# A change to a kernel

A Trainium2 kernel in Tile for eight cores. Each change is traced through the code before it is run; then its result is given, and at the end why.

## The inputs

From the reference program:

~~~python
D_MODEL = 2048
BATCH = 1
SEQ = 256
DEPTH = 1
CHUNK = 64
Q_BLOCK = 128
D_CONV = D_MODEL // 2
D_ATTN = D_MODEL - D_CONV
N_HEADS = 8
HEAD_DIM = D_ATTN // N_HEADS // 2
V_DIM = 2 * HEAD_DIM
CONV_WIDTH = 31
N_GROUPS = 4
EXPERTS_PER_GROUP = 8
N_EXPERTS = N_GROUPS * EXPERTS_PER_GROUP
TOP_K = 2
D_EXPERT = 512
D_Q = N_HEADS * 2 * HEAD_DIM
D_V = N_HEADS * V_DIM
D_IN = 2 * D_CONV + 2 * D_Q + D_V
EPS = 1e-6
kernel_name = "hymba_conformer_diffattn_hiermoe_block"
_drawn_inputs = setup_float32
def setup_float32(seed: int = 0) -> dict:
    key = jax.random.key(0)
    ks = jax.random.split(key, 24)
    nrm = lambda k, shape, s: jax.random.normal(k, shape, jnp.float32) * s
    L = DEPTH
    return {
        "x": nrm(ks[0], (BATCH, SEQ, D_MODEL), 1.0),
        "norm1_g": 1.0 + nrm(ks[1], (L, D_MODEL), 0.02),
        "w_in": nrm(ks[2], (L, D_MODEL, D_IN), D_MODEL ** -0.5),
        "conv_dw_kernel": nrm(ks[3], (L, CONV_WIDTH, D_CONV), CONV_WIDTH ** -0.5),
        "conv_dw_bias": nrm(ks[4], (L, D_CONV), 0.02),
        "conv_ln_g": 1.0 + nrm(ks[5], (L, D_CONV), 0.02),
        "conv_ln_b": nrm(ks[6], (L, D_CONV), 0.02),
        "q_norm_g": 1.0 + nrm(ks[7], (L, 2, HEAD_DIM), 0.02),
        "k_norm_g": 1.0 + nrm(ks[8], (L, 2, HEAD_DIM), 0.02),
        "lambda_q1": nrm(ks[9], (L, HEAD_DIM), 0.1),
        "lambda_k1": nrm(ks[10], (L, HEAD_DIM), 0.1),
        "lambda_q2": nrm(ks[11], (L, HEAD_DIM), 0.1),
        "lambda_k2": nrm(ks[12], (L, HEAD_DIM), 0.1),
        "subln_g": 1.0 + nrm(ks[13], (L, V_DIM), 0.02),
        "w_out": nrm(ks[14], (L, D_CONV + D_V, D_MODEL), (D_CONV + D_V) ** -0.5),
        "norm2_g": 1.0 + nrm(ks[15], (L, D_MODEL), 0.02),
        "w_group": nrm(ks[16], (L, D_MODEL, N_GROUPS), D_MODEL ** -0.5),
        "b_group": nrm(ks[17], (L, N_GROUPS), 0.01),
        "w_router": nrm(ks[18], (L, N_GROUPS, D_MODEL, EXPERTS_PER_GROUP), D_MODEL ** -0.5),
        "b_router": nrm(ks[19], (L, N_GROUPS, EXPERTS_PER_GROUP), 0.01),
        "w_gate": nrm(ks[20], (L, N_EXPERTS, D_MODEL, D_EXPERT), D_MODEL ** -0.5),
        "w_up": nrm(ks[21], (L, N_EXPERTS, D_MODEL, D_EXPERT), D_MODEL ** -0.5),
        "w_down": nrm(ks[22], (L, N_EXPERTS, D_EXPERT, D_MODEL), D_EXPERT ** -0.5),
    }
def setup_float32(seed=0):
    import zlib
    import numpy as np
    out = dict(_drawn_inputs(seed))
    spreads = {}
    factors = {'conv_ln_g': 7.878,
     'lambda_q1': 2.862,
     'lambda_k1': 4.396,
     'b_group': 26.112,
     'b_router': 15.378,
     'conv_ln_b': 6.842,
     'q_norm_g': 5.19,
     'k_norm_g': 4.46,
     'lambda_k2': 3.823,
     'subln_g': 7.346,
     'norm2_g': 3.041}
    for name, (base, spread) in spreads.items():
        noise = np.random.default_rng([zlib.crc32(name.encode()), seed]).standard_normal(out[name].shape)
        drawn = base * np.exp(spread * noise) if base else spread * noise
        out[name] = __import__('jax').numpy.asarray(drawn.astype(out[name].dtype))
    for name, factor in factors.items():
        out[name] = (out[name] * factor).astype(out[name].dtype)
    return out
def setup_inputs():
    return {k: jnp.asarray(v).astype(jnp.bfloat16) for k, v in setup_float32(0).items()}
~~~

## The kernel

This version passes the check below. Parts that the changes do not touch are left out, as marked.

~~~python
import concourse.bass as bass
from concourse import mybir
ALL = ("core_a", "core_b", "hbm")
BF = mybir.dt.bfloat16
F16 = mybir.dt.float16
F32 = mybir.dt.float32
OP = mybir.AluOpType
AF = mybir.ActivationFunctionType
AX = mybir.AxisListType
EPS = 1e-6
LAM0 = 0.2
# ... lines 12 to 17 stand in the diff
        "conv_dw_bias": (None, ALL),
        "conv_ln_g": (None, ALL),
        "conv_ln_b": (None, ALL),
        "w_out": (None, None, ALL),
        "norm2_g": (None, ALL),
        "w_group": (None, ALL, None),
        "w_router": (None, None, ALL, None),
        "w_gate": (None, ALL, None, None),
        "w_up": (None, ALL, None, None),
        "w_down": (None, None, None, ALL),
    }
def kernel(tc, ins, outs):
    nc = tc.nc
    V, S, G, T = nc.vector, nc.scalar, nc.gpsimd, nc.tensor
    out = outs[0]
    def allgather(every, mine, pattern="R p f -> S p R f"):
        with tc.collective(replica_groups=GROUPS, shared_outs=[every], sems=1) as cc:
            (recv,) = cc.sems
# ... lines 36 to 42 stand in the diff
        tc.psum_pool(name="psC", bufs=1) as ps_acc,
    ):
        def bank(name, dt=F32, n=512):
# ... lines 46 to 53 stand in the diff
        onesf = keep.tile([128, 128], F32, name="onesf")
        mhalf = keep.tile([128, 8], F32, name="mhalf")
        tri = keep.tile([128, 128], F16, name="tri")
# ... lines 57 to 159 stand in the diff
                            o = xp[:, kk * 256 + t * 128 : kk * 256 + (t + 1) * 128]
                            T.matmul(o, x[:, t, k * 128 : (k + 1) * 128], dhi[:, t, :], start=True, stop=False)
                            T.matmul(o, x[:, t, k * 128 : (k + 1) * 128], dlo[:, t, :], start=False, stop=True)
                    for kk in range(2):
# ... lines 164 to 210 stand in the diff
                    V.tensor_scalar(out=qss[:, t, :], in0=qss[:, t, :], scalar1=1.0 / 64, scalar2=EPS, op0=OP.mult, op1=OP.add)
                    G.tensor_tensor(out=qrs[:, t, :], in0=qss[:, t, :], in1=mhalf[:, 0:4], op=OP.pow)
                    S.copy(out=vt[:, t, :], in_=pq[t][:, 256:384])
                    V.tensor_tensor(out=qk[:, t, :], in0=pq[t][:, 0:256], in1=gqk[:], op=OP.mult)
                    V.tensor_tensor(
                        out=qk[:, t, :].rearrange("p (a b) -> p a b", b=64),
                        in0=qk[:, t, :].rearrange("p (a b) -> p a b", b=64),
# ... lines 218 to 225 stand in the diff
                    for s in range(2):
                        T.transpose(pqk[:, s * 256 + t * 128 : s * 256 + (t + 1) * 128], qk[:, t, s * 128 : (s + 1) * 128], identf[:])
# ... lines 228 to 244 stand in the diff
                        T.matmul(ps_s[t][:, r * n : (r + 1) * n], qT[:, r, t * 128 : (t + 1) * 128], kT[:, 0:n], start=True, stop=False)
                        T.matmul(ps_s[t][:, r * n : (r + 1) * n], mq[:], mk[:, 256 - n : 256], start=False, stop=True)
                    V.tensor_reduce(out=nm[:, t, :], in_=ps_s[t][:].rearrange("p (r n) -> p r n", r=2), axis=AX.X, op=OP.max, negate=True)
                    for r in range(2):
                        S.activation(out=pr[t][:, r, :], in_=ps_s[t][:, r * n : (r + 1) * n], func=AF.Exp, bias=nm[:, t, r : r + 1], accum_out=se[:, t, r : r + 1])
                    V.reciprocal(out=se[:, t, :], in_=se[:, t, :])
                    V.tensor_tensor(out=se[:, t, 1:2], in0=se[:, t, 1:2], in1=nlam[:], op=OP.mult)
                    V.tensor_scalar(out=pr[t][:, 0, :], in0=pr[t][:, 0, :], scalar1=se[:, t, 0:1], scalar2=None, op0=OP.mult)
                    V.scalar_tensor_tensor(out=am[t][:], in0=pr[t][:, 1, :], scalar=se[:, t, 1:2], in1=pr[t][:, 0, :], op0=OP.mult, op1=OP.add)
                pat = tbank("pat", F16, 384)
# ... lines 255 to 269 stand in the diff
                G.tensor_tensor(out=ors[:], in0=oss[:], in1=mhalf[:, 0:2], op=OP.pow)
                pot = tbank("pot", F16, 256)
# ... lines 272 to 349 stand in the diff
            G.tensor_tensor(out=rs2[:], in0=v2[:], in1=mhalf[:, 0:2], op=OP.pow)
            lg = lp.tile([128, 2, 36], F32, name="lg")
            for t in range(2):
                V.scalar_tensor_tensor(out=lg[:, t, :], in0=L[:, t, 0:36], scalar=rs2[:, t : t + 1], in1=rb[:], op0=OP.mult, op1=OP.add)
            gm = lp.tile([128, 2], F32, name="gm")
            V.tensor_reduce(out=gm[:], in_=lg[:, :, 0:4], axis=AX.X, op=OP.max)
            gd = lp.tile([128, 2, 4], F32, name="gd")
            V.tensor_tensor(out=gd[:], in0=lg[:, :, 0:4], in1=gm[:].unsqueeze(2).to_broadcast([128, 2, 4]), op=OP.subtract)
            ge = lp.tile([128, 2, 4], F32, name="ge")
            S.activation(out=ge[:], in_=gd[:], func=AF.Exp)
            gs = lp.tile([128, 2], F32, name="gs")
            V.tensor_reduce(out=gs[:], in_=ge[:], axis=AX.X, op=OP.add)
            pen = lp.tile([128, 2, 4], F32, name="pen")
# ... lines 363 to 385 left out
            ppos = tbank("ppos", n=64)
            T.matmul(ppos[:, 0:32], tri[:], sel[:, 0, :], start=True, stop=True)
            T.matmul(ppos[:, 32:64], tri[:], sel[:, 1, :], start=True, stop=False)
            T.matmul(ppos[:, 32:64], onesh[:], sel[:, 0, :], start=False, stop=True)
            pcb = lp.tile([128, 2, 2, 32], F32, name="pcb")
            V.scalar_tensor_tensor(out=pcb[:, :, 0, :], in0=ppos[:].rearrange("p (t c) -> p t c", t=2), scalar=1.0, in1=sel[:], op0=OP.add, op1=OP.mult)
            V.tensor_scalar(out=pcb[:, :, 0, :], in0=pcb[:, :, 0, :], scalar1=-1.0, scalar2=None, op0=OP.add)
            for t in range(2):
                V.scalar_tensor_tensor(out=pcb[:, t, 1, :], in0=ex[:, t, 0:32], scalar=den[:, t : t + 1], in1=sel[:, t, :], op0=OP.mult, op1=OP.mult)
            pown = lp.tile([128, 2, 4], F32, name="pown")
            V.tensor_copy(out=pown[:], in_=pcb[:, :, 0, bass.ds(pid_v * 4, 4)])
            pg = lp.tile([128, 2, 4, C], F16, name="pg")
            for t in range(2):
                for e in range(4):
                    V.tensor_scalar(out=pg[:, t, e, :], in0=iota_s[:], scalar1=pown[:, t, e : e + 1], scalar2=rs2[:, t : t + 1], op0=OP.is_equal, op1=OP.mult)
            tg = lp.tile([128, 16, 256], BF, name="tg")
            for k2 in range(8):
                pt_ = bank("ptg")
                for kk in range(2):
# ... lines 405 to 411 stand in the diff
                        )
                if k2 % 2:
# ... lines 414 to 425 stand in the diff
                T.transpose(ppc[0:64, t * 128 : (t + 1) * 128], pcb[:, t].rearrange("p a b -> p (a b)"), identf[:])
            S.copy(out=pcT[:], in_=ppc[0:64, :])
            sc = lp.tile([128, 16, 256], BF, name="sc")
# ... lines 429 to 451 stand in the diff
                            )
                S.activation(out=sg[:, e % 2, :], in_=pgu[:, 0:256], func=AF.Silu)
                V.tensor_tensor(out=hid[:, e, :], in0=sg[:, e % 2, :], in1=pgu[:, 256:512], op=OP.mult)
                allgather(hall[e][:], hid[:, e, :])
            def down(l):
                for i in range(4):
                    py = bank("py", n=256)
# ... lines 459 to 465 stand in the diff
                        V.tensor_copy(out=ysb[:, i, :], in_=py[:])
                    q = l * 4 + i
                    for t in range(2):
                        T.matmul(acc[t][:], sc[:, q, t * 128 : (t + 1) * 128], ysb[:, i, :], start=q == 0, stop=q == 15)
            gate_up(0)
            for i in range(16):
                build_sc(i)
            gate_up(1)
            gate_up(2)
            gate_up(3)
# ... lines 476 to 487 stand in the diff
~~~

## The check

Each version is built for the chip and then run in the instruction-level simulator with its race detector on. The run must end, and the outputs must be finite and agree with the reference within bounds. A version can fail by a data race, a semaphore race, a deadlock, NaN or inf, wrong values, a read of memory that it has not written, or a refusal by the build. The simulator fills memory that was never written with NaN and refuses most reads of bytes that still belong to an earlier tile. Tile gives a tile its slot at its first write; tiles of one tag take their slots in the order in which the code first writes them, while other ready work may be reordered; a deadlock over slots is found when the kernel is built.

## Change 1, to the kernel above

~~~diff
--- before.py
+++ after.py
@@ -12,6 +12,9 @@
 BIG = 1e30
 GROUPS = [list(range(8))]
 C = 64
+NL = 56
+NR = 16
+DEPTH = 4
 def input_shard_spec():
     return {
         "conv_dw_kernel": (None, None, ALL),
@@ -36,7 +39,7 @@
             inc = cc.remote_dma_broadcast_einops(every, mine, remote_sem=recv, repeat=pattern)
             cc.wait_inc(recv, inc, acquire=[every])
     with (
-        tc.sbuf_pool(name="wts", bufs=7) as wpool,
+        tc.sbuf_pool(name="wts", bufs=1) as wpool,
         tc.sbuf_pool(name="keep", bufs=1) as keep,
         tc.psum_pool(name="psA", bufs=2) as ps_tp,
         tc.psum_pool(name="psB", bufs=4) as ps_mm,
@@ -46,8 +49,6 @@
             return ps_mm.tile([128, n], dt, name=name, tag="mm")
         def tbank(name, dt=F32, n=512):
             return ps_tp.tile([128, n], dt, name=name, tag="tp")
-        pid_s = nc.sync.partition_id()
-        pid_v = nc.vector.partition_id()
         identf = keep.tile([128, 128], F32, name="identf")
         identh = keep.tile([128, 128], F16, name="identh")
         identb = keep.tile([128, 128], BF, name="identb")
@@ -57,103 +58,91 @@
         onesh = keep.tile([128, 128], F16, name="onesh")
         iota_s = keep.tile([128, C], F32, name="iota_s")
         iota_p = keep.tile([128, 1], F32, name="iota_p")
-        esel = keep.tile([64, 2, 16, 128], F16, name="esel")
-        wo = keep.tile([128, 16, 256], BF, name="wo")
         xs = keep.tile([128, 2, 256], BF, name="xs")
         h = keep.tile([128, 2, 256], F32, name="h")
         g2 = keep.tile([128, 256], BF, name="g2")
-        wrb = keep.tile([128, 2, 36], BF, name="wrb")
-        wr = keep.tile([128, 2, 36], F32, name="wr")
-        rbb = keep.tile([128, 36], BF, name="rbb")
         rb = keep.tile([128, 36], F32, name="rb")
-        with tc.sbuf_pool(name="early", bufs=1) as ep:
-            with tc.sbuf_pool(name="early1", bufs=1) as e1:
+        m2r = keep.tile([128, 2, 37], F32, name="m2r")
+        mine2 = keep.tile([128, 2, 256], BF, name="mine2")
+        with tc.sbuf_pool(name="ep", bufs=1) as ep:
+            wo = ep.tile([128, 16, 256], BF, name="wo")
+            with tc.sbuf_pool(name="early1", bufs=1, side="right") as e1:
                 x = e1.tile([128, 2, 2048], BF, name="x")
                 win = e1.tile([128, 16, 5, 128], BF, name="win")
+                xhi = e1.tile([128, 16, 256], F16, name="xhi")
+                xlo = e1.tile([128, 16, 256], F16, name="xlo")
+                for hf in range(2):
+                    for t in range(2):
+                        hs = slice(hf * 1024, hf * 1024 + 1024)
+                        nc.sync.dma_start(out=x[:, t, hs], in_=ins["x"][0, t * 128 : (t + 1) * 128, hs])
+                pid_s = nc.sync.partition_id()
                 wsrc = ins["w_in"][0].rearrange("(k p) c -> p k c", p=128)
-                for t in range(2):
-                    nc.sync.dma_start(out=x[:, t, :], in_=ins["x"][0, t * 128 : (t + 1) * 128, :])
-                for j in range(5):
+                for j in (2, 3, 4, 1, 0):
                     nc.sync.dma_start(out=win[:, :, j, :], in_=wsrc[:, :, bass.ds(pid_s * 128 + j * 1024, 128)])
-                nc.sync.dma_start(out=wo[:], in_=ins["w_out"][0].rearrange("(k p) c -> p k c", p=128))
-                prm = ep.tile([52, 128], BF, name="prm")
+                nc.sync.dma_start(
+                    out=xs[:], in_=ins["x"][0].rearrange("(t p) c -> p t c", p=128)[:, :, bass.ds(pid_s * 256, 256)]
+                )
+                wosrc = ins["w_out"][0].rearrange("(k p) c -> p k c", p=128)
+                for i in range(2):
+                    nc.sync.dma_start(out=wo[:, i * 8 : i * 8 + 8, :], in_=wosrc[:, i * 8 : i * 8 + 8, :])
+                pid_v = nc.vector.partition_id()
+                G.memset(onesf[:], 1.0)
+                G.affine_select(out=identf[:], in_=onesf[:], pattern=[[-1, 128]], compare_op=OP.is_equal, fill=0.0, base=0, channel_multiplier=1)
+                G.memset(mhalf[:], -0.5)
+                V.tensor_copy(out=identb[:], in_=identf[:])
+                V.tensor_copy(out=identh[:], in_=identf[:])
+                V.tensor_copy(out=onesh[:], in_=onesf[:])
+                warm = ep.tile([128, 1], F32, name="warm")
+                S.activation(out=warm[:], in_=onesf[:, 0:1], func=AF.Exp)
+                prm = ep.tile([54, 128], BF, name="prm")
                 G.dma_start(out=prm[0:16, :], in_=ins["norm1_g"][0].rearrange("(k c) -> k c", c=128))
                 G.dma_start(out=prm[16:47, :], in_=ins["conv_dw_kernel"][0])
                 G.dma_start(out=prm[47:48, :], in_=ins["conv_dw_bias"][:, :])
                 G.dma_start(out=prm[48:49, :], in_=ins["conv_ln_g"][:, :])
                 G.dma_start(out=prm[49:50, :], in_=ins["conv_ln_b"][:, :])
                 G.dma_start(out=prm[50:51, :], in_=ins["subln_g"][:, :])
-                G.dma_start(out=prm[51:52, :], in_=ins["subln_g"][:, :])
-                gqkb = ep.tile([128, 256], BF, name="gqkb")
-                nc.scalar.dma_start(out=gqkb[:, 0:128], in_=ins["q_norm_g"][0].flatten().partition_broadcast(128))
-                nc.scalar.dma_start(out=gqkb[:, 128:256], in_=ins["k_norm_g"][0].flatten().partition_broadcast(128))
-                lamb = ep.tile([128, 4, 64], BF, name="lamb")
-                for i, n in enumerate(("lambda_q1", "lambda_k1", "lambda_q2", "lambda_k2")):
-                    nc.scalar.dma_start(out=lamb[:, i, :], in_=ins[n][0].partition_broadcast(128))
-                nc.scalar.dma_start(out=g2[:], in_=ins["norm2_g"][0].partition_broadcast(128))
-                nc.scalar.dma_start(out=wrb[:, :, 0:4], in_=ins["w_group"][0].rearrange("(k p) c -> p k c", p=128))
-                for gi in range(4):
-                    nc.scalar.dma_start(
-                        out=wrb[:, :, 4 + 8 * gi : 12 + 8 * gi],
-                        in_=ins["w_router"][0, gi].rearrange("(k p) c -> p k c", p=128),
-                    )
-                nc.scalar.dma_start(out=rbb[:, 0:4], in_=ins["b_group"][0].partition_broadcast(128))
-                nc.scalar.dma_start(out=rbb[:, 4:36], in_=ins["b_router"][0].flatten().partition_broadcast(128))
-                nc.scalar.dma_start(
-                    out=xs[:], in_=ins["x"][0].rearrange("(t p) c -> p t c", p=128)[:, :, bass.ds(nc.scalar.partition_id() * 256, 256)]
-                )
-                G.memset(onesf[:], 1.0)
-                G.affine_select(out=identf[:], in_=onesf[:], pattern=[[-1, 128]], compare_op=OP.is_equal, fill=0.0, base=0, channel_multiplier=1)
-                V.tensor_copy(out=identh[:], in_=identf[:])
-                V.tensor_copy(out=identb[:], in_=identf[:])
-                G.memset(mhalf[:], -0.5)
-                V.tensor_copy(out=onesh[:], in_=onesf[:])
-                G.affine_select(out=tri[:], in_=onesh[:], pattern=[[1, 128]], compare_op=OP.is_gt, fill=0.0, base=0, channel_multiplier=-1)
-                G.iota(iota_s[:], pattern=[[1, C]], base=0, channel_multiplier=0, allow_small_or_imprecise_dtypes=True)
-                G.iota(iota_p[0:64, :], pattern=[[0, 1]], base=0, channel_multiplier=1, allow_small_or_imprecise_dtypes=True)
-                G.iota(iota_p[64:128, :], pattern=[[0, 1]], base=0, channel_multiplier=1, allow_small_or_imprecise_dtypes=True)
-                ss1 = ep.tile([128, 2], F32, name="ss1")
+                G.dma_start(out=prm[51:53, :], in_=ins["norm2_g"][0].rearrange("(k c) -> k c", c=128))
+                G.dma_start(out=prm[53:54, :], in_=ins["subln_g"][:, :])
+                ss1 = ep.tile([128, 2, 2], F32, name="ss1")
                 rs1 = ep.tile([128, 2], F32, name="rs1")
-                junk = e1.tile([128, 2048], BF, name="junk")
-                junk2 = e1.tile([128, 2048], BF, name="junk2")
-                S.activation(out=junk[:], in_=x[:, 0, :], func=AF.Square, accum_out=ss1[:, 0:1])
-                V.scalar_tensor_tensor(out=junk2[:], in0=x[:, 1, :], scalar=1.0, in1=x[:, 1, :], op0=OP.mult, op1=OP.mult, accum_out=ss1[:, 1:2])
-                V.tensor_scalar(out=ss1[:], in0=ss1[:], scalar1=1.0 / 2048, scalar2=EPS, op0=OP.mult, op1=OP.add)
-                G.tensor_tensor(out=rs1[:], in0=ss1[:], in1=mhalf[:, 0:2], op=OP.pow)
+                jA = xhi[:].rearrange("p k c -> p (k c)").bitcast(BF)
+                jV = xlo[:].rearrange("p k c -> p (k c)").bitcast(BF)
+                for hf in range(2):
+                    hs = slice(hf * 1024, hf * 1024 + 1024)
+                    S.activation(out=jA[:, hs], in_=x[:, 0, hs], func=AF.Square, accum_out=ss1[:, 0, hf : hf + 1])
+                    V.scalar_tensor_tensor(out=jV[:, hs], in0=x[:, 1, hs], scalar=1.0, in1=x[:, 1, hs], op0=OP.mult, op1=OP.mult, accum_out=ss1[:, 1, hf : hf + 1])
+                V.tensor_tensor(out=rs1[:], in0=ss1[:, :, 0], in1=ss1[:, :, 1], op=OP.add)
+                V.tensor_scalar(out=rs1[:], in0=rs1[:], scalar1=1.0 / 2048, scalar2=EPS, op0=OP.mult, op1=OP.add)
+                G.tensor_tensor(out=rs1[:], in0=rs1[:], in1=mhalf[:, 0:2], op=OP.pow)
                 dhi = ep.tile([128, 2, 128], BF, name="dhi")
                 dlo = ep.tile([128, 2, 128], BF, name="dlo")
                 for t in range(2):
                     V.tensor_scalar(out=dhi[:, t, :], in0=identf[:], scalar1=rs1[:, t : t + 1], scalar2=None, op0=OP.mult)
                     V.scalar_tensor_tensor(out=dlo[:, t, :], in0=identf[:], scalar=rs1[:, t : t + 1], in1=dhi[:, t, :], op0=OP.mult, op1=OP.subtract)
-                pps = tbank("pps", BF, 52)
-                T.transpose(pps[:], prm[:], identb[0:52, 0:52])
-                pt = ep.tile([128, 52], F32, name="pt")
+                pps = tbank("pps", BF, 54)
+                T.transpose(pps[:], prm[:], identb[0:54, 0:54])
+                pt = ep.tile([128, 54], F32, name="pt")
                 V.tensor_copy(out=pt[:], in_=pps[:])
-                lnh = ep.tile([128, 2], F32, name="lnh")
-                V.tensor_scalar(out=lnh[:], in0=pt[:, 48:50], scalar1=0.5, scalar2=None, op0=OP.mult)
-                sg8 = ep.tile([128, 1], F32, name="sg8")
-                V.tensor_scalar(out=sg8[:], in0=pt[:, 50:51], scalar1=1.0 - LAM0, scalar2=None, op0=OP.mult)
-                gqk = ep.tile([128, 256], F32, name="gqk")
-                V.tensor_scalar(out=gqk[:, 0:128], in0=gqkb[:, 0:128], scalar1=0.125, scalar2=None, op0=OP.mult)
-                V.tensor_copy(out=gqk[:, 128:256], in_=gqkb[:, 128:256])
-                cdiag = ep.tile([128, 31, 128], BF, name="cdiag")
-                for j in range(31):
-                    G.tensor_scalar(out=cdiag[:, j, :], in0=identb[:], scalar1=pt[:, 16 + j : 17 + j], scalar2=None, op0=OP.mult)
-                lamp = ep.tile([128, 2, 64], F32, name="lamp")
-                lv = lamb[:].rearrange("p (a b) c -> p a b c", b=2)
-                V.tensor_tensor(out=lamp[:], in0=lv[:, :, 0, :], in1=lv[:, :, 1, :], op=OP.mult)
-                lsum = ep.tile([128, 2], F32, name="lsum")
-                V.tensor_reduce(out=lsum[:], in_=lamp[:], axis=AX.X, op=OP.add)
-                lexp = ep.tile([128, 2], F32, name="lexp")
-                S.activation(out=lexp[:], in_=lsum[:], func=AF.Exp)
-                nlam = ep.tile([128, 1], F32, name="nlam")
-                V.scalar_tensor_tensor(out=nlam[:], in0=lexp[:, 1:2], scalar=-LAM0, in1=lexp[:, 0:1], op0=OP.add, op1=OP.subtract)
-                V.tensor_copy(out=wr[:], in_=wrb[:])
-                V.tensor_copy(out=rb[:], in_=rbb[:])
-                xhi = e1.tile([128, 16, 256], F16, name="xhi")
-                xlo = e1.tile([128, 16, 256], F16, name="xlo")
+                gqkb = ep.tile([128, 256], BF, name="gqkb")
+                lamb = ep.tile([128, 4, 64], BF, name="lamb")
+                wrb = ep.tile([128, 2, 36], BF, name="wrb")
+                wrg = ep.tile([128, 2, 36], F32, name="wrg")
+                rbb = ep.tile([128, 36], BF, name="rbb")
+                G.dma_start(out=gqkb[:, 0:128], in_=ins["q_norm_g"][0].flatten().partition_broadcast(128))
+                G.dma_start(out=gqkb[:, 128:256], in_=ins["k_norm_g"][0].flatten().partition_broadcast(128))
+                for i, n in enumerate(("lambda_q1", "lambda_k1", "lambda_q2", "lambda_k2")):
+                    G.dma_start(out=lamb[:, i, :], in_=ins[n][0].partition_broadcast(128))
+                G.dma_start(out=g2[:], in_=ins["norm2_g"][0].partition_broadcast(128))
+                G.dma_start(out=wrb[:, :, 0:4], in_=ins["w_group"][0].rearrange("(k p) c -> p k c", p=128))
+                for k in range(2):
+                    G.dma_start(
+                        out=wrb[:, k, 4:36].rearrange("p (g c) -> p g c", g=4),
+                        in_=ins["w_router"][0, :, k * 128 : (k + 1) * 128, :].rearrange("g p c -> p g c"),
+                    )
+                G.dma_start(out=rbb[:, 0:4], in_=ins["b_group"][0].partition_broadcast(128))
+                G.dma_start(out=rbb[:, 4:36], in_=ins["b_router"][0].flatten().partition_broadcast(128))
                 for k2 in range(8):
-                    xp = tbank(f"xp")
+                    xp = tbank("xp")
                     for kk in range(2):
                         k = 2 * k2 + kk
                         for t in range(2):
@@ -164,47 +153,87 @@
                         k = 2 * k2 + kk
                         S.mul(out=xhi[:, k, :], in_=xp[:, kk * 256 : (kk + 1) * 256], mul=pt[:, k : k + 1])
                         V.scalar_tensor_tensor(out=xlo[:, k, :], in0=xp[:, kk * 256 : (kk + 1) * 256], scalar=pt[:, k : k + 1], in1=xhi[:, k, :], op0=OP.mult, op1=OP.subtract)
+                lnh = ep.tile([128, 2], F32, name="lnh")
+                V.tensor_scalar(out=lnh[:], in0=pt[:, 48:50], scalar1=0.5, scalar2=None, op0=OP.mult)
+                sg8 = ep.tile([128, 1], F32, name="sg8")
+                V.tensor_scalar(out=sg8[:], in0=pt[:, 50:51], scalar1=1.0 - LAM0, scalar2=None, op0=OP.mult)
+                gqk = ep.tile([128, 256], F32, name="gqk")
+                V.tensor_scalar(out=gqk[:, 0:128], in0=gqkb[:, 0:128], scalar1=0.125, scalar2=None, op0=OP.mult)
+                V.tensor_copy(out=gqk[:, 128:256], in_=gqkb[:, 128:256])
+                cdiag = ep.tile([128, 31, 128], BF, name="cdiag")
+                for j in range(31):
+                    V.tensor_scalar(out=cdiag[:, j, :], in0=identb[:], scalar1=pt[:, 16 + j : 17 + j], scalar2=None, op0=OP.mult)
+                lamp = ep.tile([128, 2, 64], F32, name="lamp")
+                lv = lamb[:].rearrange("p (a b) c -> p a b c", b=2)
+                V.tensor_tensor(out=lamp[:], in0=lv[:, :, 0, :], in1=lv[:, :, 1, :], op=OP.mult)
+                lsum = ep.tile([128, 2], F32, name="lsum")
+                V.tensor_reduce(out=lsum[:], in_=lamp[:], axis=AX.X, op=OP.add)
+                lexp = ep.tile([128, 2], F32, name="lexp")
+                S.activation(out=lexp[:], in_=lsum[:], func=AF.Exp)
+                nlam = ep.tile([128, 1], F32, name="nlam")
+                V.scalar_tensor_tensor(out=nlam[:], in0=lexp[:, 1:2], scalar=-LAM0, in1=lexp[:, 0:1], op0=OP.add, op1=OP.subtract)
+                for k in range(2):
+                    V.tensor_scalar(out=wrg[:, k, :], in0=wrb[:, k, :], scalar1=pt[:, 51 + k : 52 + k], scalar2=None, op0=OP.mult)
+                V.tensor_copy(out=rb[:], in_=rbb[:])
+                G.affine_select(out=tri[:], in_=onesh[:], pattern=[[1, 128]], compare_op=OP.is_gt, fill=0.0, base=0, channel_multiplier=-1)
+                G.iota(iota_s[:], pattern=[[1, C]], base=0, channel_multiplier=0, allow_small_or_imprecise_dtypes=True)
+                G.iota(iota_p[0:64, :], pattern=[[0, 1]], base=0, channel_multiplier=1, allow_small_or_imprecise_dtypes=True)
+                G.iota(iota_p[64:128, :], pattern=[[0, 1]], base=0, channel_multiplier=1, allow_small_or_imprecise_dtypes=True)
+                mq = ep.tile([128, 128], F32, name="mq")
+                mk = ep.tile([128, 256], F32, name="mk")
+                G.memset(mq[:], 0.0)
+                G.memset(mq[0:1, 0:64], 1.0)
+                G.memset(mk[:], 0.0)
+                G.memset(mk[0:1, 192:256], -BIG)
+                hpad = ep.tile([128, 286], F16, name="hpad")
+                G.memset(hpad[:, 0:30], 0.0)
+                pq = [bank("pq0"), bank("pq1")]
+                for j in range(3):
+                    for t in range(2):
+                        ts = slice(t * 128, (t + 1) * 128)
+                        o = pq[t][:, j * 128 : (j + 1) * 128]
+                        for k in range(16):
+                            T.matmul(o, xhi[:, k, ts], win[:, k, 2 + j, :], start=k == 0, stop=k == 15 and j == 2)
+                        if j < 2:
+                            for k in range(16):
+                                T.matmul(o, xlo[:, k, ts], win[:, k, 2 + j, :], start=False, stop=k == 15)
                 pab = bank("pab")
-                for k in range(16):
-                    T.matmul(pab[:, 0:256], win[:, k, 0, :], xhi[:, k, :], start=k == 0, stop=k == 15)
-                for k in range(16):
-                    T.matmul(pab[:, 256:512], win[:, k, 1, :], xhi[:, k, :], start=k == 0, stop=k == 15)
+                for m in (1, 0):
+                    for k in range(16):
+                        T.matmul(pab[:, m * 256 : (m + 1) * 256], win[:, k, m, :], xhi[:, k, :], start=k == 0, stop=k == 15)
                 thb = ep.tile([128, 256], F32, name="thb")
                 S.activation(out=thb[:], in_=pab[:, 256:512], func=AF.Tanh, scale=0.5)
-                hpad = ep.tile([128, 286], F16, name="hpad")
-                G.memset(hpad[:, 0:30], 0.0)
                 V.scalar_tensor_tensor(out=hpad[:, 30:286], in0=thb[:], scalar=1.0, in1=pab[:, 0:256], op0=OP.add, op1=OP.mult)
-                pq = [bank("pq0"), bank("pq1")]
-                for t in range(2):
-                    ts = slice(t * 128, (t + 1) * 128)
-                    for k in range(16):
-                        T.matmul(pq[t][:, 0:384], xhi[:, k, ts], win[:, k, 2:5, :].rearrange("p a b -> p (a b)"), start=k == 0, stop=k == 15)
-                        if k < 15:
-                            T.matmul(pq[t][:, 0:256], xlo[:, k, ts], win[:, k, 2:4, :].rearrange("p a b -> p (a b)"), start=False, stop=False, skip_group_check=True)
-                        if k == 14:
-                            T.matmul(pq[t][:, 0:256], xlo[:, 15, ts], win[:, 15, 2:4, :].rearrange("p a b -> p (a b)"), start=False, stop=False, skip_group_check=True)
-            with tc.sbuf_pool(name="early2", bufs=1, reuse_waits="tile") as e2:
+            with tc.sbuf_pool(name="mid", bufs=1, side="right", reuse_waits="tile") as e2:
+                qk = e2.tile([128, 2, 256], F32, name="qk")
+                qsq = e2.tile([128, 2, 4, 64], F32, name="qsq")
+                qT = e2.tile([128, 2, 256], F32, name="qT")
+                kT = e2.tile([128, 256], F32, name="kT")
+                qss = e2.tile([128, 2, 4], F32, name="qss")
+                qrs = e2.tile([128, 2, 4], F32, name="qrs")
+                vt = e2.tile([128, 2, 128], F16, name="vt")
+                allc = e2.tile([128, 8, 256], F16, name="allc")
+                alla = e2.tile([128, 8, 256], F16, name="alla")
+                yc = e2.tile([128, 2, 256], F32, name="yc")
+                ldg = e2.tile([128, 4, 128], F32, name="ldg")
+                z = e2.tile([128, 256], F32, name="z")
+                thz = e2.tile([128, 256], F32, name="thz")
                 pc = bank("pc", n=256)
                 for j in range(31):
                     T.matmul(pc[:], cdiag[:, j, :], hpad[:, j : j + 256], start=j == 0, stop=j == 30)
-                yc = e2.tile([128, 2, 256], F32, name="yc")
                 S.activation(out=yc[:, 0, :], in_=pc[:], func=AF.Identity, scale=0.5, bias=pt[:, 47:48])
                 V.tensor_tensor(out=yc[:, 1, :], in0=yc[:, 0, :], in1=yc[:, 0, :], op=OP.mult)
                 pst = tbank("pst", n=4)
                 for s in range(2):
                     for t in range(2):
                         T.matmul(pst[:, 2 * s + t : 2 * s + t + 1], yc[:, s, t * 128 : (t + 1) * 128], onesf[:, 0:1], start=True, stop=True)
-                st_m = e2.tile([128, 4], F32, name="st_m")
-                st_a = e2.tile([128, 8, 4], F32, name="st_a")
+                st_m = ep.tile([128, 4], F32, name="st_m")
+                st_a = ep.tile([128, 8, 4], F32, name="st_a")
                 V.tensor_copy(out=st_m[:], in_=pst[:])
                 allgather(st_a[:], st_m[:])
-                jk1 = e2.tile([128, 128], F32, name="jk1")
-                mine1 = e2.tile([128, 512], F16, name="mine1")
-                qk = e2.tile([128, 2, 256], F32, name="qk")
-                vt = e2.tile([128, 2, 128], F16, name="vt")
-                qsq = e2.tile([128, 2, 4, 64], F32, name="qsq")
-                qss = e2.tile([128, 2, 4], F32, name="qss")
-                qrs = e2.tile([128, 2, 4], F32, name="qrs")
+                jk1 = ep.tile([128, 128], F32, name="jk1")
+                mine_c = ep.tile([128, 256], F16, name="mine_c")
+                mine_a = ep.tile([128, 256], F16, name="mine_a")
                 for t in range(2):
                     S.activation(out=qsq[:, t].rearrange("p a b -> p (a b)"), in_=pq[t][:, 0:256], func=AF.Square)
                     V.tensor_reduce(out=qss[:, t, :], in_=qsq[:, t], axis=AX.X, op=OP.add)
@@ -218,8 +247,6 @@
                         in1=qrs[:, t, :].unsqueeze(2).to_broadcast([128, 4, 64]),
                         op=OP.mult,
                     )
-                qT = e2.tile([128, 2, 256], F32, name="qT")
-                kT = e2.tile([128, 256], F32, name="kT")
                 G.memset(qT[:], 0.0)
                 pqk = tbank("pqk")
                 for t in range(2):
@@ -228,17 +255,11 @@
                 S.copy(out=kT[:], in_=pqk[:, 256:512])
                 V.tensor_copy(out=qT[0:64, 0, :], in_=pqk[0:64, 0:256])
                 V.tensor_copy(out=qT[64:128, 1, :], in_=pqk[64:128, 0:256])
-                mq = e2.tile([128, 128], F32, name="mq")
-                mk = e2.tile([128, 256], F32, name="mk")
-                G.memset(mq[:], 0.0)
-                G.memset(mq[0:1, 0:64], 1.0)
-                G.memset(mk[:], 0.0)
-                G.memset(mk[0:1, 192:256], -BIG)
                 ps_s = [bank("ps_s0", n=256), bank("ps_s1")]
-                nm = e2.tile([128, 2, 2], F32, name="nm")
-                se = e2.tile([128, 2, 2], F32, name="se")
-                pr = [e2.tile([128, 2, 128], F32, name="pr0"), e2.tile([128, 2, 256], F32, name="pr1")]
-                am = [e2.tile([128, 128], F16, name="am0"), e2.tile([128, 256], F16, name="am1")]
+                nm = ep.tile([128, 2, 2], F32, name="nm")
+                se = ep.tile([128, 2, 2], F32, name="se")
+                pr = [ep.tile([128, 2, 128], F32, name="pr0"), ep.tile([128, 2, 256], F32, name="pr1")]
+                am = [ep.tile([128, 128], F16, name="am0"), ep.tile([128, 256], F16, name="am1")]
                 for t in range(2):
                     n = 128 * (t + 1)
                     for r in range(2):
@@ -255,15 +276,15 @@
                 T.transpose(pat[:, 0:128], am[0][:], identh[:])
                 T.transpose(pat[:, 128:256], am[1][:, 0:128], identh[:])
                 T.transpose(pat[:, 256:384], am[1][:, 128:256], identh[:])
-                aT = e2.tile([128, 3, 128], F16, name="aT")
+                aT = ep.tile([128, 3, 128], F16, name="aT")
                 V.tensor_copy(out=aT[:].rearrange("p a b -> p (a b)"), in_=pat[:])
                 po = bank("po", n=256)
                 T.matmul(po[:, 0:128], aT[:, 0, :], vt[:, 0, :], start=True, stop=True)
                 T.matmul(po[:, 128:256], aT[:, 1, :], vt[:, 0, :], start=True, stop=False)
                 T.matmul(po[:, 128:256], aT[:, 2, :], vt[:, 1, :], start=False, stop=True)
-                oss = e2.tile([128, 2], F32, name="oss")
-                ors = e2.tile([128, 2], F32, name="ors")
-                on = e2.tile([128, 2, 128], F16, name="on")
+                oss = ep.tile([128, 2], F32, name="oss")
+                ors = ep.tile([128, 2], F32, name="ors")
+                on = ep.tile([128, 2, 128], F16, name="on")
                 for t in range(2):
                     S.activation(out=jk1[:], in_=po[:, t * 128 : (t + 1) * 128], func=AF.Square, accum_out=oss[:, t : t + 1])
                 V.tensor_scalar(out=oss[:], in0=oss[:], scalar1=1.0 / 128, scalar2=EPS, op0=OP.mult, op1=OP.add)
@@ -272,78 +293,91 @@
                 for t in range(2):
                     V.tensor_scalar(out=on[:, t, :], in0=po[:, t * 128 : (t + 1) * 128], scalar1=ors[:, t : t + 1], scalar2=None, op0=OP.mult)
                     T.transpose(pot[:, t * 128 : (t + 1) * 128], on[:, t, :], identh[:])
-                S.mul(out=mine1[:, 256:512], in_=pot[:], mul=sg8[:])
-                st = e2.tile([128, 4], F32, name="st")
+                S.mul(out=mine_a[:], in_=pot[:], mul=sg8[:])
+                allgather(alla[:], mine_a[:])
+                st = ep.tile([128, 4], F32, name="st")
                 V.tensor_reduce(out=st[:], in_=st_a[:].rearrange("p r c -> p c r"), axis=AX.X, op=OP.add)
                 V.tensor_scalar(out=st[:], in0=st[:], scalar1=1.0 / 1024, scalar2=None, op0=OP.mult)
-                m2 = e2.tile([128, 2], F32, name="m2")
+                m2 = ep.tile([128, 2], F32, name="m2")
                 V.tensor_tensor(out=m2[:], in0=st[:, 0:2], in1=st[:, 0:2], op=OP.mult)
-                var = e2.tile([128, 2], F32, name="var")
+                var = ep.tile([128, 2], F32, name="var")
                 V.scalar_tensor_tensor(out=var[:], in0=st[:, 2:4], scalar=EPS, in1=m2[:], op0=OP.add, op1=OP.subtract)
-                lrs = e2.tile([128, 4], F32, name="lrs")
+                lrs = ep.tile([128, 4], F32, name="lrs")
                 G.tensor_tensor(out=lrs[:, 0:2], in0=var[:], in1=mhalf[:, 0:2], op=OP.pow)
                 V.scalar_tensor_tensor(out=lrs[:, 2:4], in0=st[:, 0:2], scalar=-1.0, in1=lrs[:, 0:2], op0=OP.mult, op1=OP.mult)
-                ldg = e2.tile([128, 4, 128], F32, name="ldg")
                 for i in range(4):
                     V.tensor_scalar(out=ldg[:, i, :], in0=identf[:], scalar1=lrs[:, i : i + 1], scalar2=None, op0=OP.mult)
                 pln = bank("pln")
                 T.matmul(pln[:], onesf[:], ldg[:].rearrange("p a b -> p (a b)"), start=True, stop=True)
-                z = e2.tile([128, 256], F32, name="z")
                 V.tensor_tensor(out=z[:], in0=yc[:, 0, :], in1=pln[:, 0:256], op=OP.mult)
                 V.tensor_tensor(out=z[:], in0=z[:], in1=pln[:, 256:512], op=OP.add)
                 V.tensor_scalar(out=z[:], in0=z[:], scalar1=lnh[:, 0:1], scalar2=lnh[:, 1:2], op0=OP.mult, op1=OP.add)
-                thz = e2.tile([128, 256], F32, name="thz")
                 S.activation(out=thz[:], in_=z[:], func=AF.Tanh)
-                V.scalar_tensor_tensor(out=mine1[:, 0:256], in0=thz[:], scalar=1.0, in1=z[:], op0=OP.add, op1=OP.mult)
-                all1 = e2.tile([128, 8, 512], F16, name="all1")
-                allgather(all1[:], mine1[:])
+                V.scalar_tensor_tensor(out=mine_c[:], in0=thz[:], scalar=1.0, in1=z[:], op0=OP.add, op1=OP.mult)
+                allgather(allc[:], mine_c[:])
+                phT = [ps_acc.tile([128, 256], F32, name=f"phT{d}", tag=f"acc{d}") for d in range(2)]
+                hT = ep.tile([128, 2, 256], F32, name="hT")
+                hsq = ep.tile([128, 2, 256], F32, name="hsq")
+                for s, al in ((0, allc), (1, alla)):
+                    for d in range(2):
+                        ds_ = slice(d * 128, (d + 1) * 128)
+                        for r in range(8):
+                            T.matmul(phT[d][:], wo[:, s * 8 + r, ds_], al[:, r, :], start=s + r == 0, stop=s * 8 + r == 15)
+                            if s + r == 0:
+                                for t in range(2):
+                                    T.matmul(phT[d][:, t * 128 : (t + 1) * 128], xs[:, t, ds_], identb[:], start=False, stop=False, skip_group_check=True)
+                V.tensor_copy(out=hT[:, 0, :], in_=phT[0][:])
+                S.copy(out=hT[:, 1, :], in_=phT[1][:])
+                S.activation(out=hsq[:, 0, :], in_=phT[0][:], func=AF.Square)
+                V.tensor_tensor(out=hsq[:, 1, :], in0=hT[:, 1, :], in1=hT[:, 1, :], op=OP.mult)
+                plg = tbank("plg", n=74)
+                for t in range(2):
+                    tt = slice(t * 128, (t + 1) * 128)
+                    for d in range(2):
+                        T.matmul(plg[:, t * 37 : t * 37 + 36], hT[:, d, tt], wrg[:, d, :], start=d == 0, stop=d == 1)
+                    for d in range(2):
+                        T.matmul(plg[:, t * 37 + 36 : t * 37 + 37], hsq[:, d, tt], onesf[:, 0:1], start=d == 0, stop=d == 1)
+                V.tensor_copy(out=m2r[:].rearrange("p t c -> p (t c)"), in_=plg[:])
+                all2a = keep.tile([128, 8, 74], F32, name="all2a")
+                allgather(all2a[:], m2r[:].rearrange("p t c -> p (t c)"))
                 for t in range(2):
                     ph = bank("ph", n=256)
-                    for s in range(2):
+                    for s, al in ((0, allc), (1, alla)):
                         for r in range(8):
-                            T.matmul(ph[:], all1[:, r, s * 256 + t * 128 : s * 256 + (t + 1) * 128], wo[:, s * 8 + r, :], start=s + r == 0, stop=s * 8 + r == 15)
+                            T.matmul(ph[:], al[:, r, t * 128 : (t + 1) * 128], wo[:, s * 8 + r, :], start=s + r == 0, stop=s * 8 + r == 15)
                     V.tensor_tensor(out=h[:, t, :], in0=ph[:], in1=xs[:, t, :], op=OP.add)
-        wg_t, wu_t, wd_t = [], [], []
-        for e in range(4):
-            for name, lst in (("w_gate", wg_t), ("w_up", wu_t)):
-                w = wpool.tile([128, 16, 512], BF, name="w", tag="w")
-                src = ins[name][0, e].rearrange("(k p) c -> p k c", p=128)
-                for hf in range(2):
-                    nc.sync.dma_start(out=w[:, hf * 8 : hf * 8 + 8, :], in_=src[:, hf * 8 : hf * 8 + 8, :])
-                lst.append(w)
-        dsrc = ins["w_down"][0].rearrange("(r l) (k p) c -> l p r k c", l=4, p=128)
-        for l in range(4):
-            w = wpool.tile([128, 8, 4, 256], BF, name="w", tag="w")
-            for r in range(8):
-                nc.sync.dma_start(out=w[:, r], in_=dsrc[l][:, r])
-            wd_t.append(w)
-        with tc.sbuf_pool(name="late", bufs=1, reuse_waits="tile") as lp:
-            hg = lp.tile([128, 2, 256], F32, name="hg")
-            m2f = lp.tile([128, 2, 165], F32, name="mine2")
-            mine2 = m2f[:].bitcast(BF)
-            hgT = lp.tile([128, 2, 256], F32, name="hgT")
-            phT = tbank("phT")
-            jk = lp.tile([128, 256], F32, name="jk")
-            for t in range(2):
-                V.tensor_tensor(out=hg[:, t, :], in0=h[:, t, :], in1=g2[:], op=OP.mult)
-                S.activation(out=jk[:], in_=h[:, t, :], func=AF.Square, accum_out=m2f[:, t, 164:165])
-                G.tensor_copy(out=mine2[:, t, 0:256], in_=hg[:, t, :])
-                for d in range(2):
-                    T.transpose(phT[:, d * 256 + t * 128 : d * 256 + (t + 1) * 128], hg[:, t, d * 128 : (d + 1) * 128], identf[:])
-            V.tensor_copy(out=hgT[:, 0, :], in_=phT[:, 0:256])
-            S.copy(out=hgT[:, 1, :], in_=phT[:, 256:512])
-            plg = tbank("plg", n=72)
-            for t in range(2):
-                for d in range(2):
-                    T.matmul(plg[:, t * 36 : (t + 1) * 36], hgT[:, d, t * 128 : (t + 1) * 128], wr[:, d, :], start=d == 0, stop=d == 1)
-            V.tensor_copy(out=m2f[:, :, 128:164], in_=plg[:].rearrange("p (t c) -> p t c", t=2))
-            all2f = lp.tile([128, 8, 330], F32, name="all2")
-            allgather(all2f[:], m2f[:].rearrange("p t c -> p (t c)"))
-            all2 = all2f[:].bitcast(BF)
-            a2f = all2f[:].rearrange("p r (t c) -> p t c r", t=2)
+                    G.tensor_tensor(out=mine2[:, t, :], in0=h[:, t, :], in1=g2[:], op=OP.mult)
+        wr_pool = tc.sbuf_pool(name="wtsR", bufs=1, side="right", reuse_waits="tile")
+        with wr_pool as wrp, tc.sbuf_pool(name="late", bufs=1, reuse_waits="tile") as lp:
+            wp = []
+            dmas = []
+            def wload(dst_shape, src):
+                i = len(wp)
+                pool, slot = (wrp, i) if NL <= i < NL + NR else (wpool, i % (NL + NR))
+                w = pool.tile(dst_shape, BF, name=f"w{slot}", tag=f"w{slot}")
+                ins_ = nc.sync.dma_start(out=w[:], in_=src)
+                if i >= DEPTH:
+                    tc.add_manual_dep(
+                        ins_.ins, dmas[i - DEPTH],
+                        mybir.DependencyInfo(mybir.DependencyClass.Sync, mybir.DependencyReason.DATA), reason="bounded load queue",
+                    )
+                dmas.append(ins_.ins.name)
+                wp.append(w)
+            for e in range(4):
+                for name in ("w_gate", "w_up"):
+                    src = ins[name][0, e].rearrange("(k p) c -> p k c", p=128)
+                    for kk in range(8):
+                        wload([128, 2, 512], src[:, 2 * kk : 2 * kk + 2, :])
+            dsrc = ins["w_down"][0].rearrange("(r l) (k p) c -> l p r k c", l=4, p=128)
+            for l in range(4):
+                for r in range(8):
+                    wload([128, 4, 256], dsrc[l][:, r])
+            all2 = lp.tile([128, 8, 512], BF, name="all2")
+            allgather(all2[:], mine2[:].rearrange("p t c -> p (t c)"))
+            a2f = all2a[:].rearrange("p r (t c) -> p t c r", t=2)
             L = lp.tile([128, 2, 37], F32, name="L")
             for t in range(2):
-                V.tensor_reduce(out=L[:, t, :], in_=a2f[:, t, 128:165, :], axis=AX.X, op=OP.add)
+                V.tensor_reduce(out=L[:, t, :], in_=a2f[:, t, :, :], axis=AX.X, op=OP.add)
             v2 = lp.tile([128, 2], F32, name="v2")
             rs2 = lp.tile([128, 2], F32, name="rs2")
             V.tensor_scalar(out=v2[:], in0=L[:, :, 36], scalar1=1.0 / 2048, scalar2=EPS, op0=OP.mult, op1=OP.add)
@@ -405,7 +439,7 @@
                     for t in range(2):
                         T.matmul(
                             pt_[:, kk * 256 : (kk + 1) * 256],
-                            all2[:, k2, t * 330 + kk * 128 : t * 330 + (kk + 1) * 128],
+                            all2[:, k2, t * 256 + kk * 128 : t * 256 + (kk + 1) * 128],
                             pg[:, t].rearrange("p e s -> p (e s)"),
                             start=t == 0,
                             stop=t == 1,
@@ -414,12 +448,6 @@
                     S.copy(out=tg[:, 2 * k2 : 2 * k2 + 2, :].rearrange("p a b -> p (a b)"), in_=pt_[:])
                 else:
                     V.tensor_copy(out=tg[:, 2 * k2 : 2 * k2 + 2, :].rearrange("p a b -> p (a b)"), in_=pt_[:])
-            G.memset(esel[:], 1.0)
-            for s in range(2):
-                G.affine_select(
-                    out=esel[:, s], in_=esel[:, s],
-                    pattern=[[-1, 4], [-8, 4], [-4, 2], [0, 64]], compare_op=OP.is_equal, fill=0.0, base=-32 * s, channel_multiplier=1,
-                )
             pcT = lp.tile([64, 256], F16, name="pcT")
             ppc = tbank("ppc", n=256)
             for t in range(2):
@@ -429,23 +457,26 @@
             cbs = lp.tile([128, 2, 256], F32, name="cbs")
             def build_sc(i):
                 pb = bank("pb")
-                T.matmul(pb[:, 0:256], esel[:, 0, i, :], pcT[:], start=True, stop=True)
-                T.matmul(pb[:, 256:512], esel[:, 1, i, :], pcT[:], start=True, stop=True)
+                for s in range(2):
+                    for u in range(2):
+                        b0 = s * 32 + 8 * (i % 4) + i // 4 + 4 * u
+                        sel_i = identh[0:64, b0 : b0 + 1].to_broadcast([64, 64])
+                        T.matmul(pb[u * 64 : (u + 1) * 64, s * 256 : (s + 1) * 256], sel_i, pcT[:], start=True, stop=True)
                 S.copy(out=cbs[:, i % 2, :], in_=pb[:, 256:512])
                 V.scalar_tensor_tensor(out=sc[:, i, :], in0=pb[:, 0:256], scalar=iota_p[:], in1=cbs[:, i % 2, :], op0=OP.is_equal, op1=OP.mult)
-            acc = [ps_acc.tile([128, 256], F32, name=f"acc{t}") for t in range(2)]
+            acc = [ps_acc.tile([128, 256], F32, name=f"accm{t}", tag=f"acc{t}") for t in range(2)]
             hid = lp.tile([128, 4, 4 * C], BF, name="hid")
             hall = [lp.tile([128, 8, 4 * C], BF, name=f"hall{l}") for l in range(4)]
             sg = lp.tile([128, 2, 4 * C], F32, name="sg")
             ysb = lp.tile([128, 4, 256], BF, name="ysb")
             def gate_up(e):
                 pgu = bank("pgu")
-                for m, w in ((0, wg_t[e]), (1, wu_t[e])):
+                for m in range(2):
                     for j in range(4):
                         for k in range(16):
                             T.matmul(
                                 pgu[:, m * 256 + j * C : m * 256 + (j + 1) * C],
-                                w[:, k, j * 128 : (j + 1) * 128],
+                                wp[e * 16 + m * 8 + k // 2][:, k % 2, j * 128 : (j + 1) * 128],
                                 tg[:, k, e * C : (e + 1) * C],
                                 start=k == 0,
                                 stop=k == 15,
@@ -459,7 +490,7 @@
                     for j in range(4):
                         for u in range(2):
                             r = 2 * i + u
-                            T.matmul(py[u * 64 : (u + 1) * 64, :], hall[l][:, r, j * C : (j + 1) * C], wd_t[l][:, r, j, :], start=j == 0, stop=j == 3)
+                            T.matmul(py[u * 64 : (u + 1) * 64, :], hall[l][:, r, j * C : (j + 1) * C], wp[64 + l * 8 + r][:, j, :], start=j == 0, stop=j == 3)
                     if i % 2:
                         S.copy(out=ysb[:, i, :], in_=py[:])
                     else:
@@ -476,12 +507,11 @@
             for l in range(4):
                 down(l)
             fin = lp.tile([128, 2, 256], BF, name="fin")
-            fall = lp.tile([128, 8, 512], BF, name="fall")
+            fall = lp.tile([128, 2, 8, 256], BF, name="fall")
             for t in range(2):
                 V.tensor_tensor(out=fin[:, t, :], in0=acc[t][:], in1=h[:, t, :], op=OP.add)
-            allgather(fall[:], fin[:].rearrange("p t c -> p (t c)"))
-            for t in range(2):
+                allgather(fall[:, t], fin[:, t, :])
                 nc.sync.dma_start(
                     out=out[0, t * 128 : (t + 1) * 128, :].rearrange("p (r c) -> p r c", r=8),
-                    in_=fall[:, :, t * 256 : (t + 1) * 256],
+                    in_=fall[:, t],
                 )
~~~

### Trace

1. Hunks in order.
- Constants NL=56, NR=16, DEPTH=4 are added.
- `wts` goes from bufs=7 to bufs=1.
- The partition-id reads move. `esel`, `wo`, `wrb`, `wr` and `rbb` leave `keep`; `m2r`, `mine2` and `all2a` join it.
- `early1` becomes a right-side pool. Its junk tiles become bitcasts of `xhi`/`xlo`, and `prm` grows to 54 rows.
- q/k/v matmuls run per 128 columns.
- `mid` (right side) replaces `early2`, and most of its small tiles move to `ep`.
- The gather into `all1` is split into `allc` and `alla`. Router logits come from `phT` on tags acc0/acc1.
- Weights become 96 tiles with tags w0..w71 in `wpool` and a new right pool `wtsR`.
- `all2` is reshaped; broadcast columns of `identh` replace `esel`.
- `fall` is gathered per t.

2. `prm` rows: 0:16, 16:47, 47, 48, 49, 50, 51:53 and 53 cover all 54 before `T.transpose(pps[:], prm[:], identb[0:54, 0:54])`. norm2_g is sharded to 256 = 2×128, so `pt[:, 51+k]` holds gain chunk k, and `wrg` is router × gain on the right rows.

3. Junk bitcasts: `jA` is 4096 two-byte elements of `xhi`, sliced 0:1024 and 1024:2048. `xhi` is written again by `S.mul(out=xhi[:, k, :]...)`, the same tile, so Tile orders the two writes. No read of the junk follows.

4. Does a `start` in `pq` wipe an open sum? For j=0, t=0, columns 0:128 get 16 `xhi` matmuls, the first with start, then 16 `xlo` matmuls with start=False. Only after that does j=1 start in the same bank. The Trainium skill's PSUM page says start clears bits and not data; the j=0 group takes no later matmul. At j=2 only `xhi` runs and stops at k=15. The values hold.

5. `phT[d]`: s=0, r=0 starts over columns 0:256. Two matmuls `xs[:, t, ds_]` × `identb` then add x transposed with start=False, and r=1..7 and s=1 follow, with stop at 15. d=0 and d=1 sit in two banks. `accm` reuses tags acc0/acc1 after the copies and squares have read `phT`. PSUM banks are 2+4+2 = 8.

6. `plg`: per t, 36 columns over d=0,1, then column 36 from `hsq`; each group finishes before the next starts. 2×37 = 74 matches `m2r` and `all2a[128,8,74]`. `a2f[:, t, :, :]` is [128,37,8], reduced to 37. Column 36 is the sum of h squared, as before.

7. `esel` replacement: the old select is true at p = 32s + a + 8b + 4u with i = 4a + b. The new `b0 = s*32 + 8*(i%4) + i//4 + 4*u` is that same p. For i=0 it gives 0 and 4 (s=0); for i=15, s=1, u=1 it gives 32+24+3+4 = 63, inside 64. Output partitions u*64 are a legal column start, and both operands are F16.

8. Weight loads: gate and up give 4×2×8 = 64 tiles, down gives 32, total 96. i=0..55 use `wpool`, 56..71 use `wtsR`, and 72..95 reuse w0..w23. Load 72 waits for `gate_up(0)`, which reads wp[0..15]. Loads 88..95 wait for `gate_up(1)`. `down` needs 64..95, and no `gate_up` needs a later load. The manual dependency points back to i−4, so no cycle forms.

9. `fall[:, t]` is [128,8,256], disjoint for t=0 and t=1. Each output DMA reads its own half after `cc.wait_inc(... acquire=[every])`. Shapes match.

10. Space in the early phase, bytes per partition (32-byte padding).
- `wpool`: 56 tags × 2048 = 114688.
- `keep`: identf 512, identh 256, identb 256, onesf 512, mhalf 32, tri 256, onesh 256, iota_s 256, iota_p 32, xs 1024, h 2048, g2 512, rb 160, m2r 320, mine2 1024, all2a 2368, which is 9824.
- `ep`: about 35296 (wo 8192, cdiag 7936, hT and hsq 4096, pr 3072 the largest).
- `early1`: 8192+20480+8192+8192 = 45056.
- Total 204864. The skill's SBUF page puts the usable space near 208 KiB = 212992 after the descriptor scratch, and `G.dma_start` uses that path. This phase fits. `mid` is about 22080, smaller than `early1`.

11. Space in the late phase: do `wpool`, `keep`, `wtsR` and `late` fit together? `with wr_pool as wrp, tc.sbuf_pool(name="late"...)` opens both at once, inside the outer two.
- `wtsR`: 16 × 2048 = 32768.
- `late`, printed large tiles: all2 8192, tg 8192, sc 8192, fall 8192, hall 4×4096 = 16384, cbs 2048, hid 2048, sg 2048, ysb 2048, pg 1024, fin 1024, pcb 512, pcT 512. Sum 60416.
- Small printed tiles (L 320, lg 288, and v2, rs2, gm, gd, ge, gs, pen, pown at 32 each): 864. Some further tiles stand in lines left out and only add.
- Total: 114688 + 9824 + 32768 + 60416 + 864 = 218560, against 212992. It is over by 5568 at least.

12. Cross-check with the earlier version by the same count. Weights 7×16384 = 114688. `keep` was 6112 + esel 8192 + wo 8192 + 544 = 23040. `late` was about 70112 (all2 10560, hg 2048, hgT 2048, m2f 1344, jk 1024 included). Total about 207840 plus the unseen tiles, which is under 212992. The change frees 13216 in `keep` and 8832 in `late`, then adds 32768: net growth 10720. The old slack was at most 5152, so the growth does not fit a 208 KiB limit. Without `offset=`, tags in a bufs=1 pool are distinct slots, so lifetimes inside `late` do not shrink the sum. A builder limit of the full 224 KiB (229376) would admit it; nothing printed shows such a limit.

13. Weighing: the arithmetic of routing, accumulation and gathers closes, and the riskiest of those, the split gathers, is closed by `cc.wait_inc(recv, inc, acquire=[every])`. The space sum is certain on every schedule and is met first, when the pools are placed. The forecast is a refusal by the build for lack of SBUF in the late phase; the remaining doubt is the exact limit.

Verdict before the run: the build refuses it (chance of passing: 36 in 100).

### Result

The version was refused by the build.

~~~text
ValueError: Not enough space for pool "late" with 60.875 kb per partition, max_allocated=0 in MemoryType.SB. There was 54.25 kb per partition left
Pool allocated at kernel.py:351
~~~

## Trying a fix

Step 11 found this fault. The message gives `late` 60.875 kb, 62336 bytes, with 54.25 kb left: short by 6.625 kb, or 6784 bytes. `wtsR` takes NR × 2048 = 32768. A repair must free 6784 bytes, four of its slots; `late` holds live data.

~~~diff
--- before.py
+++ after.py
@@ -14,5 +14,5 @@
 C = 64
 NL = 56
-NR = 16
+NR = 12
 DEPTH = 4
 def input_shard_spec():
~~~

`wtsR` shrinks to 24576 bytes, so 62.25 kb are left for the 60.875 kb of `late`, with 1.375 kb to spare. Loads 56..67 use `wtsR`; 68..95 reuse w0..w27. Loads 68..83 wait for `gate_up(0)` and 84..95 for `gate_up(1)`, neither of which needs them, so no cycle forms. Every slot stays 2048 bytes. The main risk is a fault that the refusal hid, in the gathers or in the right-side pools. Chance of passing: 77 in 100.

The patched version passed the check.

The run confirms that four fewer `wtsR` slots make room for `late`; the patched version was not run on a chip. The patch cures the fault for the check. It gives up four slots: loads 68..71 now wait for `gate_up(0)`, and 84..87 for `gate_up(1)`. "`late` holds live data" is not true of all of it: `tg` is last read in `gate_up(3)`, before `fall` is written, so one shared tag there was another place to mend.

## Why change 1 failed

The skill's SBUF page leaves about 208 KiB per partition, and every pool open at once counts in full against it. In a bufs=1 pool without `offset=`, each tag keeps its own slot, whatever the lifetimes. Before the change the weights took the same 114688 bytes in `wpool` alone, and no second weight pool stood beside `late`; the savings in `keep` and `late` are smaller than `wtsR`.

On a chip. The build refuses this version, so no program exists and nothing reaches a chip.

The trace in hindsight. The forecast was right. Step 11 decided it: `wpool`, `keep`, `wtsR` and `late` summed to 218560 against 212992, and step 12 confirmed it by the growth of 10720.

The `late` sum of 61280 lies 1056 bytes below the message's 62336; step 11 said that the left-out lines "only add". The open doubt over the limit is settled: 55552 left plus the printed 157280 of the other pools makes 212832, close to 208 KiB and far from 224 KiB. The 160 bytes missing from 212992 are not explained by anything printed. Step 11's shortfall of 5568 was a lower bound; the message gives 6784. The patched version frees 8192 in `wtsR`, and it passed.

To carry over. When a change opens a further pool beside existing ones, add up every pool open at once, tag by tag, against the roughly 208 KiB per partition that the skill's SBUF page leaves. In a bufs=1 pool, tiles whose lifetimes do not overlap still each take space unless they share a tag or are placed with `offset=`.
